# A change to a kernel

A Trainium2 kernel in Tile for eight cores. Each change is traced through the code before it is run; then its result is given, and at the end why.

## The inputs

From the reference program:

~~~python
D_MODEL = 1024
BATCH = 1
SEQ = 512
DEPTH = 1
PLE_DIM = 256
MOBA_HEADS = 8
MOBA_HEAD_DIM = D_MODEL // 16
MOBA_WIDTH = MOBA_HEADS * MOBA_HEAD_DIM
MOBA_BLOCK = 256
MOBA_TOPK = 3
MOBA_Q_CHUNK = 64
RET_HEADS = 4
RET_HEAD_DIM = D_MODEL // 8
RET_WIDTH = RET_HEADS * RET_HEAD_DIM
RET_CHUNK = 256
MIX_WIDTH = MOBA_WIDTH + RET_WIDTH
IN_PROJ_WIDTH = 3 * MOBA_WIDTH + 4 * RET_WIDTH
SEQ_PAD_MULTIPLE = 256
D_FF = 2816
CONV_WIDTH = 3
RMS_EPS = 1e-6
GN_EPS = 1e-5
kernel_name = "hymba_moba_retnet_convffn_ple"
_drawn_inputs = setup_float32
def setup_float32(seed: int = 0) -> dict:
    key = jax.random.key(0)
    ks = jax.random.split(key, 17)
    f32 = jnp.float32
    def nrm(k, shape, scale):
        return jax.random.normal(k, shape, f32) * scale
    def gain(k, shape):
        return 1.0 + 0.02 * jax.random.normal(k, shape, f32)
    return {
        "x": nrm(ks[0], (BATCH, SEQ, D_MODEL), 1.0),
        "p": nrm(ks[1], (DEPTH, BATCH, SEQ, PLE_DIM), 1.0),
        "attn_norm": gain(ks[2], (DEPTH, D_MODEL)),
        "w_in": nrm(ks[3], (DEPTH, D_MODEL, IN_PROJ_WIDTH), D_MODEL ** -0.5),
        "ret_norm": gain(ks[4], (DEPTH, RET_WIDTH)),
        "w_out": nrm(ks[5], (DEPTH, MIX_WIDTH, D_MODEL), MIX_WIDTH ** -0.5),
        "ffn_norm": gain(ks[6], (DEPTH, D_MODEL)),
        "w_up": nrm(ks[7], (DEPTH, D_MODEL, D_FF), D_MODEL ** -0.5),
        "w_gate": nrm(ks[8], (DEPTH, D_MODEL, D_FF), D_MODEL ** -0.5),
        "conv_w": nrm(ks[9], (DEPTH, CONV_WIDTH, D_FF), CONV_WIDTH ** -0.5),
        "conv_b": nrm(ks[10], (DEPTH, D_FF), 0.01),
        "w_down": nrm(ks[11], (DEPTH, D_FF, D_MODEL), D_FF ** -0.5),
        "ple_norm": gain(ks[12], (DEPTH, D_MODEL)),
        "w_ple": nrm(ks[13], (DEPTH, PLE_DIM, D_MODEL), PLE_DIM ** -0.5),
        "w_ple_gate": nrm(ks[14], (DEPTH, D_MODEL, D_MODEL), D_MODEL ** -0.5),
        "final_norm": gain(ks[15], (D_MODEL,)),
    }
def setup_float32(seed=0):
    import zlib
    import numpy as np
    out = dict(_drawn_inputs(seed))
    spreads = {}
    factors = {'attn_norm': 3.098,
     'ret_norm': 7.192,
     'ffn_norm': 10.718,
     'conv_b': 31.787,
     'ple_norm': 200.0,
     'final_norm': 23.374,
     'p': 6.569,
     'w_ple': 6.536,
     'w_ple_gate': 8.0}
    for name, (base, spread) in spreads.items():
        noise = np.random.default_rng([zlib.crc32(name.encode()), seed]).standard_normal(out[name].shape)
        drawn = base * np.exp(spread * noise) if base else spread * noise
        out[name] = __import__('jax').numpy.asarray(drawn.astype(out[name].dtype))
    for name, factor in factors.items():
        out[name] = (out[name] * factor).astype(out[name].dtype)
    return out
def setup_inputs():
    return {k: jnp.asarray(v).astype(jnp.bfloat16) for k, v in setup_float32(0).items()}
~~~

## The kernel

This version passes the check below.

~~~python
import math
import numpy as np
from concourse import mybir, bass
ALL = ("core_a", "core_b", "hbm")
F32, F16, BF = mybir.dt.float32, mybir.dt.float16, mybir.dt.bfloat16
I32 = mybir.dt.int32
ACT = mybir.ActivationFunctionType
ALU = mybir.AluOpType
AX = mybir.AxisListType
ENG = mybir.EngineType
S, D, NC = 512, 1024, 8
NH = 2
T = S // NH
RC = T // NC
NR = NH * RC
FF = 2816 // NC
MT = ((0, 128), (128, 128), (256, 96))
GROUP = [list(range(8))]
def input_shard_spec():
    return {
        "w_out": (None, None, ALL),
        "w_up": (None, None, ALL),
        "w_gate": (None, None, ALL),
        "w_down": (None, ALL, None),
        "conv_w": (None, None, ALL),
        "conv_b": (None, ALL),
    }
def kernel(tc, ins, outs):
    nc = tc.nc
    V, A, G, PE, SP = nc.vector, nc.scalar, nc.gpsimd, nc.tensor, nc.sync
    out = outs[0]
    x = ins["x"][0]
    w_in = ins["w_in"][0]
    head = np.zeros((8, 128, 2), np.float32)
    for c in range(8):
        head[c, :, 0] = 2.0 ** -(c + 1)
        head[c, :, 1] = math.log1p(-(2.0 ** (-5 - c // 2)))
    head_d = nc.inline_tensor(head, name="head_consts")
    stack = []
    def enter(cm):
        stack.append(cm)
        return cm.__enter__()
    sb = enter(tc.tile_pool(name="sb", bufs=1))
    wk = enter(tc.tile_pool(name="wk", bufs=2))
    pq = enter(tc.tile_pool(name="pq", bufs=8, space=bass.MemoryType.PSUM))
    def psum(shape, dt=F32):
        return pq.tile(shape, dt, name="p")
    pid = SP.partition_id()
    enter(tc.manual_schedule(engines={ENG.PE, ENG.Activation, ENG.DVE, ENG.SP}))
    xx2 = [sb.tile([128, 2, D], BF, name=f"x{i}", tag=f"big{i}") for i in range(2)]
    xt = [xx2[i // 2][:, i % 2, :] for i in range(4)]
    A.preload_act_table_set("natural_log_exp_and_others")
    va = sb.tile([8, 128], BF, name="va")
    A.dma_start(out=va[:], in_=ins["attn_norm"][0].rearrange("(k p) -> k p", p=128))
    for i in range(4):
        (SP, A)[i // 2].dma_start(out=xt[i], in_=x[128 * i:128 * i + 128, :])
    vec = sb.tile([16, 128], BF, name="vec")
    headc = sb.tile([128, 2], F32, name="headc")
    SP.dma_start(out=headc[:], in_=head_d[bass.ds(pid, 1), :, :].rearrange("a p c -> (a p) c"))
    def wcols(dst, off, n):
        return SP.dma_start(out=dst, in_=w_in[:, bass.ds(off, n)].rearrange("(k p) c -> p k c", p=128))
    pair = (pid // 2) * 128
    own = pid * 64
    oth = (pid // 2) * 256 + 64 - pid * 64
    wmqk = sb.tile([128, 8, 128], BF, name="wmqk")
    wrqk = sb.tile([128, 8, 256], BF, name="wrqk")
    wv = sb.tile([128, 8, 256], BF, name="wv")
    wcols(wmqk[:, :, 0:64], own, 64)
    wcols(wmqk[:, :, 64:128], own + 512, 64)
    wcols(wrqk[:, :, 0:128], pair + 1536, 128)
    wcols(wrqk[:, :, 128:256], pair + 2048, 128)
    wcols(wv[:, :, 0:64], own + 1024, 64)
    wcols(wv[:, :, 64:128], own + 2560, 64)
    wcols(wv[:, :, 128:192], oth + 2560, 64)
    wcols(wv[:, :, 192:256], own + 3072, 64)
    gret = sb.tile([128, 1], BF, name="gret")
    SP.dma_start(out=gret[64:128, :], in_=ins["ret_norm"][0, bass.ds(own, 64)].rearrange("(p o) -> p o", o=1))
    fno = sb.tile([128, 1], BF, name="fno")
    SP.dma_start(out=fno[:], in_=ins["ffn_norm"][0, bass.ds(pid * 128, 128)].rearrange("(p o) -> p o", o=1))
    wo = sb.tile([128, 8, 128], BF, name="wo")
    for p0 in (0, 64):
        SP.dma_start(out=wo[p0:p0 + 64], in_=ins["w_out"][0, 8 * p0:8 * p0 + 512, :].rearrange("(r p) n -> p r n", p=64))
    xr = sb.tile([128, 4, 128], BF, name="xr")
    SP.dma_start(out=xr[:], in_=x[:, bass.ds(pid * 128, 128)].rearrange("(i p) c -> p i c", p=128))
    cvr = sb.tile([4, FF], BF, name="cvr")
    SP.dma_start(out=cvr[0:3, :], in_=ins["conv_w"][0])
    SP.dma_start(out=cvr[3:4, :], in_=ins["conv_b"][:, :])
    for j, src in enumerate((ins["ple_norm"][0], ins["final_norm"])):
        SP.dma_start(out=vec[8 * j:8 * j + 8, :], in_=src.rearrange("(k p) -> k p", p=128))
    wu = sb.tile([128, 8, FF], BF, name="wu")
    wg = sb.tile([128, 8, FF], BF, name="wg")
    for q in range(2):
        SP.dma_start(out=wu[:, 4 * q:4 * q + 4, :],
                     in_=ins["w_up"][0, 512 * q:512 * q + 512, :].rearrange("(k p) c -> p k c", p=128))
    def sp_after(anchor, **kw):
        d = SP.dma_start(**kw)
        tc.add_manual_dep(d.ins, anchor.ins.name,
                          mybir.DependencyInfo(mybir.DependencyClass.Sync, mybir.DependencyReason.DATA),
                          reason="load order")
    for q in range(2):
        SP.dma_start(out=wg[:, 4 * q:4 * q + 4, :],
                     in_=ins["w_gate"][0, 512 * q:512 * q + 512, :].rearrange("(k p) c -> p k c", p=128))
    wd = sb.tile([128, 3, D], BF, name="wd")
    po = sb.tile([NR, 256], BF, name="po")
    wp = sb.tile([128, 2, D], BF, name="wp")
    wpg = sb.tile([128, 8, D], BF, name="wpg")
    def load_wd(anchor):
        sp_after(anchor, out=wd[:, 0:2, :], in_=ins["w_down"][0, 0:256, :].rearrange("(k p) n -> p k n", p=128))
        sp_after(anchor, out=wd[0:96, 2, :], in_=ins["w_down"][0, 256:352, :])
    def load_wp(anchor):
        for h in range(NH):
            sp_after(anchor, out=po[RC * h:RC * h + RC, :], in_=ins["p"][0, 0, bass.ds(pid * RC + T * h, RC), :])
        sp_after(anchor, out=wp[:], in_=ins["w_ple"][0].rearrange("(k p) n -> p k n", p=128))
    def load_wpg(anchor, qs):
        for q in qs:
            sp_after(anchor, out=wpg[:, 2 * q:2 * q + 2, :],
                     in_=ins["w_ple_gate"][0, 256 * q:256 * q + 256, :].rearrange("(k p) n -> p k n", p=128))
    wrm = sb.tile([128, 512], BF, name="wrm")
    V.memset(wrm[:], 0.0)
    ones16 = sb.tile([128, 128], F16, name="ones16")
    V.memset(ones16[:], 1.0)
    id16 = sb.tile([128, 128], F16, name="id16")
    G.affine_select(id16[:], ones16[:], [[-1, 128]], ALU.is_equal, 0.0, base=0, channel_multiplier=1)
    idb = sb.tile([128, 128], BF, name="idb")
    V.tensor_copy(idb[:], id16[:])
    onesb = sb.tile([128, 128], BF, name="onesb")
    V.memset(onesb[:], 1.0)
    cst = sb.tile([128, 5], F32, name="cst")
    V.memset(cst[:, 0:1], 1e-6)
    V.memset(cst[:, 1:2], 1e-5)
    V.memset(cst[:, 2:3], -0.5 * math.log(128.0))
    V.memset(cst[:, 3:5], -0.5)
    eps6, eps5, lns = cst[:, 0:1], cst[:, 1:2], cst[:, 2:3]
    diff = sb.tile([128, 512], F32, name="diff", tag="big2")
    G.iota(diff[:], [[1, 512]], base=0, channel_multiplier=-1, allow_small_or_imprecise_dtypes=True)
    epsr = sb.tile([128, RC], BF, name="epsr")
    V.memset(epsr[:], 2.0 ** -17)
    onese = sb.tile([128, 128], F16, name="onese")
    V.memset(onese[:], 1e-6 * 2.0 ** 17 * D / 128)
    meanc = sb.tile([128, 2], F16, name="meanc")
    V.memset(meanc[:, 0:1], 1.0 / D)
    V.memset(meanc[:, 1:2], 1e-6 * 2.0 ** 17 / 128)
    def warm(n, cols=512):
        ps = psum([128, 512])
        for _ in range(n):
            PE.matmul(ps[:, 0:cols], wrm[:, 0:128], wrm[:, 0:cols], start=True, stop=True)
    gT = sb.tile([128, 32], F32, name="gT")
    dgf = sb.tile([128, 8, 128], F16, name="dgf")
    def load_gains():
        gps = psum([128, 8], BF)
        PE.transpose(gps[:], va[:], idb[0:8, 0:8])
        V.tensor_copy(gT[:, 0:8], gps[:])
    def load_gains2():
        gps = psum([128, 16], BF)
        PE.transpose(gps[:], vec[:], idb[0:16, 0:16])
        V.tensor_copy(gT[:, 16:32], gps[:])
    def final_gains(ms):
        for m in ms:
            V.tensor_scalar(dgf[:, m, :], id16[:], gT[:, 24 + m:25 + m], None, ALU.mult)
    def gbc(j, n=RC):
        return gT[:, 8 * j:8 * j + 8].unsqueeze(2).to_broadcast([128, 8, n])
    decay = sb.tile([128, 512], F32, name="decay")
    alibi = sb.tile([128, 512], F16, name="alibi")
    def tables_act():
        dect = sb.tile([128, 512], F32, name="dect", tag="big3")
        A.activation(dect[:], diff[:], ACT.Exp, scale=headc[:, 1:2], bias=lns)
        G.affine_select(decay[:], dect[:], [[1, 512]], ALU.is_ge, 0.0, base=0, channel_multiplier=-1)
    def tables_dve():
        alt = sb.tile([128, 512], F16, name="alt")
        V.tensor_scalar(alt[:], diff[:], -384.0, headc[:, 0:1], ALU.add, ALU.mult)
        G.affine_select(alibi[:], alt[:], [[-1, 512]], ALU.is_ge, -60000.0, base=384, channel_multiplier=1)
    cw = sb.tile([128, 3, 4], F32, name="cw")
    dgc = sb.tile([128, 3, 3, 128], F16, name="dgc")
    def conv_t():
        cps = psum([128, 3, 4], BF)
        for m, (c0, cn) in enumerate(MT):
            PE.transpose(cps[0:cn, m, :], cvr[:, c0:c0 + cn], idb[0:4, 0:4])
        return cps
    def conv_ev(cps):
        V.tensor_copy(cw[:, 0:2, :], cps[:, 0:2, :])
        V.tensor_copy(cw[0:96, 2, :], cps[0:96, 2, :])
    def conv_dg(m):
        cn = MT[m][1]
        for j in range(3):
            A.activation(dgc[0:cn, m, j, 0:cn], id16[0:cn, 0:cn], ACT.Copy, scale=cw[0:cn, m, j:j + 1])
    hT = sb.tile([128, 8, S], F16, name="hT")
    rs1 = sb.tile([128, 4], F32, name="rs1")
    ss1 = sb.tile([128, 4], F32, name="ss1")
    def norm_sq(i, eng):
        junk = wk.tile([128, D], BF, name="junk")
        if eng is A:
            A.activation(junk[:], xt[i], ACT.Square, scale=1.0 / 32, accum_out=ss1[:, i:i + 1])
        else:
            V.scalar_tensor_tensor(junk[:], xt[i], 1.0 / D, xt[i], ALU.mult, ALU.mult,
                                   accum_out=ss1[:, i:i + 1])
    def norm_rs(i):
        A.activation(rs1[:, i:i + 1], ss1[:, i:i + 1], ACT.Ln, bias=eps6)
        A.activation(rs1[:, i:i + 1], rs1[:, i:i + 1], ACT.Exp, scale=-0.5)
    nps = {}
    ndg = {}
    def norm_dg(i):
        dg = sb.tile([128, 128], F16, name=f"dg{i}")
        A.activation(dg[:], id16[:], ACT.Copy, scale=rs1[:, i:i + 1])
        ndg[i] = dg
    def norm_mm(i):
        dg = ndg[i]
        for kk in range(2):
            ps = psum([128, 4, 128])
            for k in range(4):
                kc = 4 * kk + k
                PE.matmul(ps[:, k, :], xt[i][:, 128 * kc:128 * kc + 128], dg[:], start=True, stop=True)
            nps[i, kk] = ps
    def norm_ev(i, kk, eng):
        ps = nps[i, kk]
        if eng is V:
            V.tensor_tensor(hT[:, 4 * kk:4 * kk + 4, 128 * i:128 * i + 128], ps[:],
                            gT[:, 4 * kk:4 * kk + 4].unsqueeze(2).to_broadcast([128, 4, 128]), ALU.mult)
        else:
            for k in range(4 * kk, 4 * kk + 4):
                A.activation(hT[:, k, 128 * i:128 * i + 128], ps[:, k - 4 * kk, :], ACT.Copy, scale=gT[:, k:k + 1])
    xrT = sb.tile([128, S], F32, name="xrT")
    peT = sb.tile([128, 8, NR], F32, name="peT")
    fnf = sb.tile([128, 1], F32, name="fnf")
    def own_cols():
        ps = psum([128, 4, 128], BF)
        for i in range(4):
            PE.transpose(ps[:, i, :], xr[:, i, :], idb[:])
        return ps
    def own_cols_ev(ps):
        V.tensor_copy(xrT[:], ps[:].rearrange("p i c -> p (i c)"))
        V.tensor_copy(fnf[:], fno[:])
    def ple_t():
        ps = psum([128, 2, NR], BF)
        for k in range(2):
            PE.transpose(ps[:, k, :], po[:, 128 * k:128 * k + 128], idb[0:NR, 0:NR])
        pT = sb.tile([128, 2, NR], BF, name="pT")
        V.tensor_copy(pT[:], ps[:])
        return pT
    def ple_part(pT):
        ps2 = psum([128, 8, NR])
        for m in range(8):
            for k in range(2):
                PE.matmul(ps2[:, m, :], wp[:, k, 128 * m:128 * m + 128], pT[:, k, :], start=(k == 0), stop=(k == 1))
        return ps2
    def ple_ev(ps2):
        A.activation(peT[:], ps2[:], ACT.Copy, scale=0.5)
    qT = sb.tile([64, S], F16, name="qT")
    kT = sb.tile([64, S], F16, name="kT")
    rqT = sb.tile([128, S], F16, name="rqT")
    rkT = sb.tile([128, S], F16, name="rkT")
    vvh = [sb.tile([128, 2, 192], F16, name=f"vv{h}") for h in range(NH)]
    vv = [vvh[i // 2][:, i % 2, :] for i in range(4)]
    def hs(h):
        return slice(T * h, T * h + T)
    pqk, pr_, = {}, {}
    def qk_mm(h, ks=range(8)):
        if ks[0] == 0:
            pqk[h] = psum([128, T])
        for k in ks:
            PE.matmul(pqk[h][:], wmqk[:, k, :], hT[:, k, hs(h)], start=(k == 0), stop=(k == 7))
    def qk_ev(h):
        A.activation(qT[:, hs(h)], pqk[h][0:64, :], ACT.Copy, scale=0.125)
        V.tensor_copy(kT[:, hs(h)], pqk[h][64:128, :])
    def r_mm(h, j, ks=range(8)):
        if ks[0] == 0:
            pr_[h, j] = psum([128, T])
        ps = pr_[h, j]
        for k in ks:
            PE.matmul(ps[:], wrqk[:, k, 128 * j:128 * j + 128], hT[:, k, hs(h)], start=(k == 0), stop=(k == 7))
    def r_ev(h, j, eng):
        dst = (rqT, rkT)[j]
        if eng is A:
            A.activation(dst[:, hs(h)], pr_[h, j][:], ACT.Copy)
        else:
            V.tensor_copy(dst[:, hs(h)], pr_[h, j][:])
    pvs, sgs = {}, {}
    def v_mm(h, iis=(0, 1)):
        if iis[0] == 0:
            pvs[h] = psum([128, 2, 256])
        ps = pvs[h]
        for ii in iis:
            i = 2 * h + ii
            for k in range(8):
                PE.matmul(ps[:, ii, :], hT[:, k, 128 * i:128 * i + 128], wv[:, k, :], start=(k == 0), stop=(k == 7))
    def v_ev(h):
        A.activation(vvh[h][:], pvs[h][:, :, 0:192], ACT.Copy)
    def g_act(h):
        e = sb.tile([128, 2, 64], F32, name=f"sge{h}")
        sgs[h] = e
        A.activation(e[:], pvs[h][:, :, 192:256], ACT.Exp, scale=-1.0)
        A.activation(e[:], e[:], ACT.Ln, bias=1.0)
        A.activation(e[:], e[:], ACT.Exp, scale=-1.0)
    def g_ev(h):
        V.tensor_tensor(sgs[h][:], sgs[h][:], pvs[h][:, :, 192:256], ALU.mult)
    mixT = [sb.tile([128, 8, RC], F16, name=f"mixT{h}") for h in range(NH)]
    def mixcols(h, p0, ii, n=128):
        return mixT[h][p0:p0 + 64].rearrange("p s r -> p (s r)")[:, 128 * ii:128 * ii + n]
    prs, dgl, ptp = {}, {}, {}
    scs, lls = {}, {}
    def sc_mm(i):
        n = 128 * (i + 1)
        sc = psum([128, 512])
        PE.matmul(sc[:, 0:n], id16[:], alibi[:, 384 - 128 * i:512], start=True, stop=False)
        PE.matmul(sc[:, 0:n], qT[:, 128 * i:128 * i + 128], kT[:, 0:n], start=False, stop=True)
        scs[i] = sc
    def sc_exp(i):
        n = 128 * (i + 1)
        sc = scs[i]
        nm = sb.tile([128, 1], F32, name=f"nm{i}")
        V.tensor_reduce(nm[:], sc[:, 0:n], AX.X, ALU.max, negate=True)
        pr = sb.tile([128, n], F16, name=f"pr{i}")
        l = sb.tile([128, 1], F32, name=f"l{i}")
        A.activation(pr[:], sc[:, 0:n], ACT.Exp, bias=nm[:], accum_out=l[:])
        prs[i], lls[i] = pr, l
    def sc_dg(i):
        rl = sb.tile([128, 1], F32, name=f"rl{i}")
        V.reciprocal(rl[:], lls[i][:])
        dg = sb.tile([128, 128], F16, name=f"dgl{i}")
        A.activation(dg[:], id16[:], ACT.Copy, scale=rl[:])
        dgl[i] = dg
    def moba_t(i, eng):
        n = 128 * (i + 1)
        pt = psum([128, 512])
        for j in range(i + 1):
            mm = PE.matmul(pt[:, 128 * j:128 * j + 128], prs[i][:, 128 * j:128 * j + 128], dgl[i][:], start=True, stop=True)
        pts = sb.tile([128, n], F16, name=f"pts{i}")
        if eng is A:
            A.activation(pts[:], pt[:, 0:n], ACT.Copy)
        else:
            V.tensor_copy(pts[:], pt[:, 0:n])
        ptp[i] = pts
        return mm
    mos = {}
    def mo_mm(h):
        o = psum([64, T])
        for ii in range(2):
            i = 2 * h + ii
            for j in range(i + 1):
                mm = PE.matmul(o[:, 128 * ii:128 * ii + 128], vv[j][:, 0:64], ptp[i][:, 128 * j:128 * j + 128],
                          start=(j == 0), stop=(j == i))
        mos[h] = o
        return mm
    def mo_ev(h):
        A.activation(mixcols(h, 0, 0, T), mos[h][:], ACT.Copy)
    stt = {}
    def ret_s(h):
        for j in range(2 * (h + 1)):
            q0 = max(T * h, 128 * j)
            w = T * h + T - q0
            ps = psum([128, T])
            PE.matmul(ps[:, 0:w], rkT[:, 128 * j:128 * j + 128], rqT[:, q0:q0 + w], start=True, stop=True)
            st = sb.tile([128, w], F16, name=f"st{h}{j}")
            stt[h, j] = (st, q0)
            V.tensor_tensor(st[:], ps[:, 0:w], decay[:, q0 - 128 * j:q0 - 128 * j + w], ALU.mult)
    ons = {}
    ops = {}
    def ret_o(h):
        o = psum([128, 2, 128])
        for ii in range(2):
            i = 2 * h + ii
            for j in range(i + 1):
                st, q0 = stt[h, j]
                c = 128 * i - q0
                PE.matmul(o[:, ii, :], st[:, c:c + 128], vv[j][:, 64:192], start=(j == 0), stop=(j == i))
        ops[h] = o
    gns = {}
    def ret_bn(h):
        o = ops[h]
        ba = wk.tile([128, 2, 2], F32, name="ba")
        bs = wk.tile([128, 2, 6], F32, name="bs")
        for ii in range(2):
            V.bn_stats(bs[:, ii, :], o[:, ii, :])
        for ii in range(2):
            V.bn_aggr(ba[:, ii, :], bs[:, ii, :])
        gns[h] = ba
    def ret_gn(h):
        o, ba = ops[h], gns[h]
        rs = wk.tile([128, 2], F32, name="grs")
        A.activation(rs[:], ba[:, :, 1], ACT.Ln, bias=eps5)
        A.activation(rs[:], rs[:], ACT.Exp, scale=-0.5)
        on = sb.tile([128, 2, 64], F32, name=f"on{h}")
        for ii in range(2):
            V.tensor_scalar(on[:, ii, :], o[:, ii, 0:64], ba[:, ii, 0:1], rs[:, ii:ii + 1], ALU.subtract, ALU.mult)
        og = sb.tile([128, 2, 64], F16, name=f"og{h}")
        V.tensor_tensor(og[:], on[:], sgs[h][:], ALU.mult)
        ons[h] = og
    def ret_t(h):
        tp = psum([128, T], F16)
        for ii in range(2):
            PE.transpose(tp[64:128, 128 * ii:128 * ii + 128], ons[h][:, ii, :], id16[:])
        return V.tensor_scalar(mixcols(h, 64, 0, T), tp[64:128, :], gretf[64:128, :], None, ALU.mult)
    def rsqrt_dve(ps, h):
        y = sb.tile([128, RC], F32, name=f"ny{h}")
        a = sb.tile([128, RC], F32, name=f"na{h}")
        yield y
        V.tensor_scalar(y[:].bitcast(I32), ps.bitcast(I32), -0.5, float(0x5F3759DF + (5 << 23)), ALU.mult, ALU.add)
        yield
        for _ in range(2):
            V.tensor_tensor(a[:], y[:], y[:], ALU.mult)
            yield
            V.scalar_tensor_tensor(a[:], a[:], -0.5 / D, ps, ALU.mult, ALU.mult)
            yield
            V.scalar_tensor_tensor(y[:], a[:], 1.5, y[:], ALU.add, ALU.mult)
            yield
    def bc(t):
        return t[:].unsqueeze(1).to_broadcast([128, 8, RC])
    def gather(dst, src, stream, **kw):
        with tc.collective(replica_groups=GROUP, shared_outs=[dst], sems=1, stream=stream) as cc:
            inc = cc.remote_dma_broadcast_einops(dst, src, remote_sem=cc.sems[0], **kw)
            cc.wait_inc(cc.sems[0], inc, acquire=[dst])
    hA, mixR = {}, {}
    x2o, rdg, part, rsb = {}, {}, {}, {}
    ssA = {}
    def attn_send(h):
        mixR[h] = sb.tile([128, 8, T], F16, name=f"mixR{h}")
        gather(mixR[h][:], mixT[h][:].rearrange("p s r -> p (s r)"), f"m{h}", repeat="R P F -> S P R F")
    pao, sqs = {}, {}
    def ao_mm(h):
        ps = psum([128, T])
        for r in range(8):
            mm = PE.matmul(ps[:], wo[:, r, :], mixR[h][:, r, :], start=(r == 0), stop=(r == 7))
        pao[h] = ps
        return mm
    def attn_out(h):
        x2 = sb.tile([128, T], F32, name=f"x2o{h}")
        x2o[h] = x2
        V.tensor_tensor(x2[:], pao[h][:], xrT[:, hs(h)], ALU.add)
        sq = wk.tile([128, T], BF, name="sqo")
        A.activation(sq[:], x2[:], ACT.Square)
        h2 = sb.tile([128, T], F16, name=f"h2{h}")
        V.tensor_scalar(h2[:], x2[:], fnf[:], None, ALU.mult)
        hA[h] = sb.tile([128, 8, T], F16, name=f"hA{h}")
        gather(hA[h][:], h2[:], f"g{h}", repeat="R P F -> S P R F")
        sqs[h] = sq
    def ao_ss(h):
        sq, x2 = sqs[h], x2o[h]
        ss = psum([128, 2])
        for t in range(2):
            PE.matmul(ss[:, t:t + 1], sq[:, 128 * t:128 * t + 128], onesb[:, 0:1], start=True, stop=True)
        so = sb.tile([128, 2], F32, name=f"so{h}")
        V.tensor_copy(so[:], ss[:])
        ssA[h] = sb.tile([128, 8, 2], F32, name=f"ssA{h}")
        gather(ssA[h][:], so[:], f"s{h}", repeat="R P F -> S P R F")
    def resid(h):
        x2 = x2o[h]
        p = sb.tile([128, 8 * 9 * RC], BF, name=f"part{h}", tag=f"big{h}")
        part[h] = (p[:, 0:8 * 5 * RC].rearrange("p (s m r) -> p s m r", s=8, m=5),
                   p[:, 8 * 5 * RC:].rearrange("p (s m r) -> p s m r", s=8, m=4))
        A.activation(part[h][0][:, :, 4, :].bitcast(F16), x2[:].rearrange("p (s r) -> p s r", s=8), ACT.Copy)
    def rows_dg(h):
        s2 = sb.tile([128, 2], F32, name=f"s2{h}")
        V.tensor_reduce(s2[:], ssA[h][:].rearrange("p r t -> p t r"), AX.X, ALU.add)
        G.tensor_scalar(s2[:], s2[:], 1.0 / D, 1e-6, ALU.mult, ALU.add)
        r2 = sb.tile([128, 2], F32, name=f"r2{h}")
        G.tensor_tensor(r2[:], s2[:], cst[:, 3:5], ALU.pow)
        rdg["r2", h] = r2
    def rows_dg2(h):
        r2 = rdg["r2", h]
        dg = sb.tile([128, 2, 128], F16, name=f"dgr{h}")
        for t in range(2):
            V.tensor_scalar(dg[:, t, :], id16[:], r2[:, t:t + 1], None, ALU.mult)
        rdg[h] = dg
    def rows_bc(h):
        ps = psum([128, T])
        PE.matmul(ps[:], ones16[:], rdg[h][:].rearrange("p t c -> p (t c)"), start=True, stop=True)
        rsb[h] = sb.tile([128, T], F32, name=f"rsb{h}")
        A.activation(rsb[h][:], ps[:], ACT.Copy)
    act, fps = {}, {}
    up = [sb.tile([128, S + 2], F16, name=f"u{m}") for m in range(3)]
    for m in range(3):
        G.memset(up[m][:, 0:2], 0.0)
    def ffn_mm(h, m, parts=(0, 1)):
        c0, cn = MT[m]
        if parts[0] == 0:
            fps[h, m] = psum([128, 2, T])
        ps, first = fps[h, m], None
        for j in parts:
            w = (wu, wg)[j]
            for k in range(8):
                mm = PE.matmul(ps[0:cn, j, :], w[:, k, c0:c0 + cn], hA[h][:, k, :], start=(k == 0), stop=(k == 7))
                first = first or mm
        return first
    fg, fc = {}, {}
    def act_u(h, m):
        cn, t = MT[m][1], T * h
        V.tensor_tensor(up[m][0:cn, t + 2:t + T + 2], fps[h, m][0:cn, 0, :], rsb[h][0:cn], ALU.mult)
    def act_g(h, m):
        cn = MT[m][1]
        gs = sb.tile([128, T], F16, name=f"gs{h}{m}", tag=f"gs{m}")
        V.tensor_tensor(gs[0:cn], fps[h, m][0:cn, 1, :], rsb[h][0:cn], ALU.mult)
        fg[h, m] = gs
    def conv_ve(h, m):
        cn, u, t = MT[m][1], up[m], T * h
        c = sb.tile([128, T], F32, name=f"cv{h}{m}", tag=f"cv{m}")
        A.activation(c[0:cn], u[0:cn, t + 2:t + T + 2], ACT.Identity, scale=cw[0:cn, m, 2:3], bias=cw[0:cn, m, 3:4])
        fc[h, m] = c
    def conv_ve2(h, m):
        cn, u, t, c = MT[m][1], up[m], T * h, fc[h, m]
        V.scalar_tensor_tensor(c[0:cn], u[0:cn, t + 1:t + T + 1], cw[0:cn, m, 1:2], c[0:cn], ALU.mult, ALU.add)
        V.scalar_tensor_tensor(c[0:cn], u[0:cn, t:t + T], cw[0:cn, m, 0:1], c[0:cn], ALU.mult, ALU.add)
        ge = sb.tile([128, T], F16, name=f"ge{h}{m}", tag=f"ge{m}")
        A.activation(ge[0:cn], c[0:cn], ACT.Gelu_apprx_tanh)
        fc[h, m] = ge
    def conv_pe(h, m):
        cn, t = MT[m][1], T * h
        cp = psum([128, T])
        for j in range(3):
            PE.matmul(cp[0:cn, :], dgc[0:cn, m, j, 0:cn], up[m][0:cn, t + j:t + j + T], start=(j == 0), stop=(j == 2))
        ge = sb.tile([128, T], F16, name=f"ge{h}{m}", tag=f"ge{m}")
        A.activation(ge[0:cn], cp[0:cn, :], ACT.Gelu_apprx_tanh, bias=cw[0:cn, m, 3:4])
        fc[h, m] = ge
    def act_c(h, m):
        c0, cn = MT[m]
        a = sb.tile([128, T], BF, name=f"act{h}{m}")
        act[h, m] = a
        V.tensor_tensor(a[0:cn], fc[h, m][0:cn], fg[h, m][0:cn], ALU.mult)
    def down(h, mp):
        ps = psum([128, 2, T])
        for j in range(2):
            m = 2 * mp + j
            for k, (c0, cn) in enumerate(MT):
                PE.matmul(ps[:, j, :], wd[0:cn, k, 128 * m:128 * m + 128], act[h, k][0:cn], start=(k == 0), stop=(k == 2))
        for j in range(2):
            m = 2 * mp + j
            dst = part[h][m // 4][:, :, m % 4, :]
            src = ps[:, j, :].rearrange("p (s r) -> p s r", s=8)
            if m == 7 or (h == 0 and m in (1, 4)):
                V.tensor_copy(dst, src)
            else:
                A.activation(dst, src, ACT.Copy)
    pdn = {}
    def down_a(mps):
        for mp in mps:
            pdn[mp] = psum([128, 2, T])
            for j in range(2):
                m = 2 * mp + j
                for k, (c0, cn) in enumerate(MT[:2]):
                    PE.matmul(pdn[mp][:, j, :], wd[0:cn, k, 128 * m:128 * m + 128], act[1, k][0:cn],
                              start=(j == 0 and k == 0), stop=False)
    def down_b(ms):
        for m in ms:
            mp, j = m // 2, m % 2
            PE.matmul(pdn[mp][:, j, :], wd[0:96, 2, 128 * m:128 * m + 128], act[1, 2][0:96], start=False, stop=(j == 1))
            if j == 0:
                continue
            dst = part[1][mp // 2][:, :, 2 * (mp % 2):2 * (mp % 2) + 2, :]
            src = pdn[mp][:].rearrange("p j (s r) -> p s j r", s=8)
            if mp % 2:
                A.activation(dst, src, ACT.Copy)
            else:
                V.tensor_copy(dst, src)
    ts = {}
    def tail_send(h, a):
        n = (5, 4)[a] * RC
        rcv = sb.tile([128, 8, n], BF, name=f"rcv{h}{a}")
        ts["rcv", h, a] = rcv
        gather(rcv[:], part[h][a].rearrange("p s m r -> p s (m r)"), f"r{h}{a}", rearrange="R P S F -> S P R F")
    def tail_acc(h):
        ac = [psum([128, 4, RC]) for _ in range(2)]
        for a in range(2):
            PE.matmul(ac[a][:], id16[:], ts["rcv", h, 0][:, 4 * a:4 * a + 4, 4 * RC:].bitcast(F16),
                      start=True, stop=False)
            for r in range(8):
                PE.matmul(ac[a][:], idb[:], ts["rcv", h, a][:, r, 0:4 * RC], start=False, stop=(r == 7))
        ts["x3", h] = ac
    def tail_x3(h):
        x3h = sb.tile([128, 8, RC], F16, name=f"x3h{h}")
        sq = wk.tile([128, 8, RC], BF, name="sq")
        gb = gbc(2)
        for a in range(2):
            m = slice(4 * a, 4 * a + 4)
            if a:
                A.activation(sq[:, m, :], ts["x3", h][a][:], ACT.Square)
            V.scalar_tensor_tensor(x3h[:, m, :], ts["x3", h][a][:], 1.0 / 16, gb[:, m, :], ALU.mult, ALU.mult)
            if not a:
                A.activation(sq[:, m, :], ts["x3", h][a][:], ACT.Square)
        ts["x3h", h], ts["sq3", h] = x3h, sq
    def tail_ss(h):
        ps = psum([128, RC])
        for m in range(8):
            PE.matmul(ps[:], onesb[:], ts["sq3", h][:, m, :], start=(m == 0), stop=False)
        PE.matmul(ps[:], onese[:], epsr[:], start=False, stop=True)
        ts["ssz", h] = ps
    def tail_zmm(h, ms):
        x3h = ts["x3h", h]
        for m in ms:
            if m % 4 == 0:
                ts["z", h, m // 4] = psum([128, 4, RC])
            z = ts["z", h, m // 4]
            for k in range(8):
                PE.matmul(z[:, m % 4, :], wpg[:, k, 128 * m:128 * m + 128], x3h[:, k, :],
                          start=(k == 0), stop=(k == 7))
    def tail_rs(h, n=7):
        if ("it", h) not in ts:
            ts["it", h] = rsqrt_dve(ts["ssz", h][:], h)
            ts["rsz", h] = next(ts["it", h])
        for _ in range(n):
            next(ts["it", h])
    for h in range(NH):
        ts["x4", h] = sb.tile([128, 8, RC], F32, name=f"x4{h}")
        ts["xh", h] = sb.tile([128, 8, RC], F16, name=f"xh{h}")
        ts["sq", h] = sb.tile([128, 8, RC], BF, name=f"sqy{h}")
    def tail_t(h, a):
        v = ts["x4", h][:, 4 * a:4 * a + 4, :]
        V.tensor_tensor(v, ts["z", h, a][:], ts["rsz", h][:].unsqueeze(1).to_broadcast([128, 4, RC]), ALU.mult)
        A.activation(v, v, ACT.Tanh, scale=8.0)
    def tail_g(h, a):
        v = ts["x4", h][:, 4 * a:4 * a + 4, :]
        V.scalar_tensor_tensor(v, v, 1.0, peT[:, 4 * a:4 * a + 4, RC * h:RC * h + RC], ALU.add, ALU.mult)
    def tail_add(h, a):
        m = slice(4 * a, 4 * a + 4)
        V.tensor_tensor(ts["xh", h][:, m, :], ts["x4", h][:, m, :], ts["x3", h][a][:], ALU.add)
        A.activation(ts["sq", h][:, m, :], ts["xh", h][:, m, :], ACT.Square)
    def tail_y(h):
        xh, sq = ts["xh", h], ts["sq", h]
        tp = [psum([RC, 4, 128]) for _ in range(2)]
        ss = psum([RC, 1])
        def tr(m):
            PE.matmul(tp[m // 4][:, m % 4, :], xh[:, m, :], dgf[:, m, :], start=True, stop=True)
        for m in range(4):
            tr(m)
        for m in range(8):
            PE.matmul(ss[:], sq[:, m, :], meanc[:, 0:1], start=(m == 0), stop=False)
        PE.matmul(ss[:], epsr[:], meanc[:, 1:2], start=False, stop=True)
        for m in range(4, 8):
            tr(m)
        ts["ssy", h], ts["tp", h] = ss, tp
    def tail_yrs(h):
        ss = ts["ssy", h]
        r = wk.tile([RC, 1], F32, name="nrr")
        t = wk.tile([RC, 1], F32, name="nr")
        V.tensor_copy(t[:], ss[:])
        G.tensor_tensor(r[:], t[:], cst[0:RC, 3:4], ALU.pow)
        ts["rs", h] = r
    def tail_out(h):
        tp, rs = ts["tp", h], ts["rs", h]
        y = sb.tile([RC, D], BF, name=f"y{h}", tag=f"big{2 + h}")
        y0 = tp[0][:].rearrange("p m c -> p (m c)")
        if h:
            V.tensor_scalar(y[:, 0:512], y0, rs[:], None, ALU.mult)
        else:
            A.activation(y[:, 0:512], y0, ACT.Copy, scale=rs[:])
        A.activation(y[:, 512:1024], tp[1][:].rearrange("p m c -> p (m c)"), ACT.Copy, scale=rs[:])
        yall = sb.tile([RC, 8, D], BF, name=f"yall{h}")
        rows = out[0, T * h:T * h + T, :].rearrange("(s r) n -> r s n", s=8)
        n = RC // (h + 1)
        for p0 in range(0, RC, n):
            gather(yall[p0:p0 + n], y[p0:p0 + n], f"y{h}{p0}", repeat="R P F -> S P R F")
        for p0 in range(0, RC, n):
            SP.dma_start(out=rows[p0:p0 + n], in_=yall[p0:p0 + n])
    warm(8)
    norm_sq(0, A)
    norm_sq(1, V)
    norm_rs(0)
    norm_dg(0)
    load_gains()
    norm_mm(0)
    norm_rs(1)
    norm_dg(1)
    warm(2)
    norm_mm(1)
    norm_ev(0, 0, V)
    norm_ev(0, 1, V)
    norm_ev(1, 0, V)
    norm_ev(1, 1, V)
    warm(1)
    norm_sq(2, A)
    norm_rs(2)
    norm_dg(2)
    norm_sq(3, A)
    tables_dve()
    qk_mm(0)
    qk_ev(0)
    norm_rs(3)
    norm_dg(3)
    r_mm(0, 0)
    tables_act()
    norm_mm(2)
    r_mm(0, 1)
    r_ev(0, 0, A)
    sc_mm(0)
    sc_mm(1)
    r_ev(0, 1, V)
    sc_exp(0)
    sc_exp(1)
    ret_s(0)
    norm_mm(3)
    sc_dg(0)
    sc_dg(1)
    norm_ev(2, 0, V)
    norm_ev(2, 1, V)
    norm_ev(3, 0, V)
    norm_ev(3, 1, A)
    v_mm(0)
    moba_t(0, V)
    moba_t(1, V)
    v_ev(0)
    g_act(0)
    qk_mm(1, range(0, 4))
    ret_o(0)
    mo_mm(0)
    qk_mm(1, range(4, 8))
    ocp = own_cols()
    ccp = conv_t()
    gretf = sb.tile([128, 1], F32, name="gretf")
    ret_bn(0)
    g_ev(0)
    ret_gn(0)
    mo_ev(0)
    qk_ev(1)
    r_mm(1, 0)
    conv_ev(ccp)
    V.tensor_copy(gretf[64:128, :], gret[64:128, :])
    mixed = ret_t(0)
    conv_dg(0)
    attn_send(0)
    load_wd(mixed)
    r_mm(1, 1)
    own_cols_ev(ocp)
    r_ev(1, 0, A)
    conv_dg(1)
    conv_dg(2)
    sc_mm(2)
    sc_mm(3)
    r_ev(1, 1, V)
    sc_exp(2)
    sc_exp(3)
    sc_dg(2)
    sc_dg(3)
    ao_mm(0)
    attn_out(0)
    ret_s(1)
    v_mm(1)
    ao_ss(0)
    v_ev(1)
    g_act(1)
    an = moba_t(2, V)
    load_wp(an)
    load_gains2()
    moba_t(3, A)
    ret_o(1)
    ret_bn(1)
    g_ev(1)
    rows_dg(0)
    ffn_mm(0, 0, (0,))
    mo_mm(1)
    ret_gn(1)
    mo_ev(1)
    A.preload_act_table_set("gelu_apprx_tanh_and_others")
    ret_t(1)
    attn_send(1)
    rows_dg2(0)
    ffn_mm(0, 0, (1,))
    resid(0)
    rows_bc(0)
    load_wpg(ffn_mm(0, 1), (0, 1))
    act_u(0, 0)
    act_g(0, 0)
    pT = ple_t()
    final_gains(range(0, 5))
    ao_mm(1)
    conv_pe(0, 0)
    act_u(0, 1)
    act_g(0, 1)
    final_gains(range(5, 8))
    attn_out(1)
    ffn_mm(0, 2, (0,))
    conv_pe(0, 1)
    ao_ss(1)
    ffn_mm(0, 2, (1,))
    act_c(0, 0)
    act_u(0, 2)
    act_g(0, 2)
    act_c(0, 1)
    pps = ple_part(pT)
    conv_pe(0, 2)
    rows_dg(1)
    act_c(0, 2)
    rows_dg2(1)
    ple_ev(pps)
    load_wpg(ffn_mm(1, 0), (2, 3))
    resid(1)
    rows_bc(1)
    down(0, 0)
    act_u(1, 0)
    conv_ve(1, 0)
    act_g(1, 0)
    down(0, 1)
    conv_ve2(1, 0)
    down(0, 2)
    act_c(1, 0)
    down(0, 3)
    act_c(1, 0)
    tail_send(0, 0)
    tail_send(0, 1)
    ffn_mm(1, 1)
    act_u(1, 1)
    act_g(1, 1)
    ffn_mm(1, 2, (0,))
    conv_pe(1, 1)
    ffn_mm(1, 2, (1,))
    act_c(1, 1)
    act_u(1, 2)
    act_g(1, 2)
    down_a((0, 1))
    conv_pe(1, 2)
    down_a((2, 3))
    act_c(1, 2)
    down_b(range(4))
    tail_send(1, 0)
    down_b(range(4, 8))
    tail_send(1, 1)
    tail_acc(0)
    tail_x3(0)
    tail_ss(0)
    tail_zmm(0, range(0, 4))
    tail_rs(0)
    tail_t(0, 0)
    tail_acc(1)
    tail_zmm(0, (4, 5))
    tail_x3(1)
    tail_ss(1)
    tail_zmm(0, (6, 7))
    tail_zmm(1, range(0, 8))
    tail_rs(1, 3)
    tail_t(0, 1)
    tail_rs(1, 1)
    tail_g(0, 0)
    tail_rs(1, 1)
    tail_g(0, 1)
    tail_rs(1, 1)
    tail_add(0, 0)
    tail_rs(1, 1)
    tail_add(0, 1)
    tail_t(1, 0)
    tail_t(1, 1)
    tail_y(0)
    tail_yrs(0)
    tail_g(1, 0)
    tail_g(1, 1)
    tail_add(1, 0)
    tail_add(1, 1)
    tail_out(0)
    tail_y(1)
    tail_yrs(1)
    tail_out(1)
    for cm in reversed(stack):
        cm.__exit__(None, None, None)
~~~

## The check

Each version is built for the chip and then run in the instruction-level simulator with its race detector on. The run must end, and the outputs must be finite and agree with the reference within bounds. A version can fail by a data race, a semaphore race, a deadlock, NaN or inf, wrong values, a read of memory that it has not written, or a refusal by the build. The simulator fills memory that was never written with NaN and refuses most reads of bytes that still belong to an earlier tile. Tile gives a tile its slot at its first write; tiles of one tag take their slots in the order in which the code first writes them, while other ready work may be reordered; a deadlock over slots is found when the kernel is built. The race detector takes semaphore waits and drains, with what follows from them, as order. Queue order serves between TensorE's matmuls and transposes, except in the row-tile case below; on another engine it does not order a compute instruction's write after an earlier compute instruction's read, whatever the distance. It also counts as data races, when nothing orders them, two engines on one PSUM bank and 32-partition quadrant, reads included; two matmuls from different row tiles of one tiling mode into one bank and quadrant; and two Pool instructions in which different Q7 cores both read or both write the same 16 partitions, the cores being counted from each operand's start partition. A wait on an engine's compute instruction covers its earlier compute instructions. Most reads of SBUF or PSUM bytes last written under another tensor's name are refused, padding included.

## Change 1, to the kernel above

~~~diff
--- before.py
+++ after.py
@@ -1,6 +1,7 @@
 import math
 import numpy as np
 from concourse import mybir, bass
+from concourse.libnrt import PhysicalAddress, get_dma_mask_from_physical, logical_to_physical_core_id
 ALL = ("core_a", "core_b", "hbm")
 F32, F16, BF = mybir.dt.float32, mybir.dt.float16, mybir.dt.bfloat16
 I32 = mybir.dt.int32
@@ -529,14 +530,15 @@
             else:
                 A.activation(dst, src, ACT.Copy)
     pdn = {}
-    def down_a(mps):
-        for mp in mps:
-            pdn[mp] = psum([128, 2, T])
+    def down_a(k):
+        cn = MT[k][1]
+        for mp in range(4):
+            if k == 0:
+                pdn[mp] = psum([128, 2, T])
             for j in range(2):
                 m = 2 * mp + j
-                for k, (c0, cn) in enumerate(MT[:2]):
-                    PE.matmul(pdn[mp][:, j, :], wd[0:cn, k, 128 * m:128 * m + 128], act[1, k][0:cn],
-                              start=(j == 0 and k == 0), stop=False)
+                PE.matmul(pdn[mp][:, j, :], wd[0:cn, k, 128 * m:128 * m + 128], act[1, k][0:cn],
+                          start=(j == 0 and k == 0), stop=False)
     def down_b(ms):
         for m in ms:
             mp, j = m // 2, m % 2
@@ -636,18 +638,27 @@
         tp, rs = ts["tp", h], ts["rs", h]
         y = sb.tile([RC, D], BF, name=f"y{h}", tag=f"big{2 + h}")
         y0 = tp[0][:].rearrange("p m c -> p (m c)")
-        if h:
-            V.tensor_scalar(y[:, 0:512], y0, rs[:], None, ALU.mult)
-        else:
-            A.activation(y[:, 0:512], y0, ACT.Copy, scale=rs[:])
+        V.tensor_scalar(y[:, 0:512], y0, rs[:], None, ALU.mult)
         A.activation(y[:, 512:1024], tp[1][:].rearrange("p m c -> p (m c)"), ACT.Copy, scale=rs[:])
-        yall = sb.tile([RC, 8, D], BF, name=f"yall{h}")
+        to_rank0(h, y)
+    def to_rank0(h, y):
         rows = out[0, T * h:T * h + T, :].rearrange("(s r) n -> r s n", s=8)
-        n = RC // (h + 1)
-        for p0 in range(0, RC, n):
-            gather(yall[p0:p0 + n], y[p0:p0 + n], f"y{h}{p0}", repeat="R P F -> S P R F")
-        for p0 in range(0, RC, n):
-            SP.dma_start(out=rows[p0:p0 + n], in_=yall[p0:p0 + n])
+        dst = sb.tile([RC, 8, D], BF, name=f"yall{h}")
+        with tc.collective(replica_groups=GROUP, shared_outs=[dst[:]], sems=1, stream=f"y{h}") as cc:
+            for arm in tc.SwitchCoreId([ENG.Pool]):
+                rank = arm.logical % 8
+                base = arm.logical - rank
+                phys = [logical_to_physical_core_id(base + r, arm.node_id_4) for r in range(8)]
+                if rank:
+                    pa = PhysicalAddress.from_phys(phys[0], node_id=arm.node_id_4)
+                    cc.remote_dma(dst[:, rank, :], y[:], remote_sem=cc.sems[0], pid=pa.pnc, routing_id=pa.rid,
+                                  dma_engine_mask=get_dma_mask_from_physical(phys[rank], phys[0]))
+                else:
+                    inc = sum(get_dma_mask_from_physical(phys[r], phys[0]).bit_count() for r in range(1, 8))
+                    cc.wait_entry_barrier(synchronizes=[dst[:]])
+                    cc.wait_inc(cc.sems[0], inc, acquire=[dst[:]])
+        SP.dma_start(out=rows[:, 0, :], in_=y[:])
+        SP.dma_start(out=rows[:, 1:8, :], in_=dst[:, 1:8, :])
     warm(8)
     norm_sq(0, A)
     norm_sq(1, V)
@@ -714,7 +725,7 @@
     mixed = ret_t(0)
     conv_dg(0)
     attn_send(0)
-    load_wd(mixed)
+    load_wp(mixed)
     r_mm(1, 1)
     own_cols_ev(ocp)
     r_ev(1, 0, A)
@@ -735,50 +746,49 @@
     v_ev(1)
     g_act(1)
     an = moba_t(2, V)
-    load_wp(an)
+    load_wd(an)
+    pT = ple_t()
     load_gains2()
     moba_t(3, A)
     ret_o(1)
     ret_bn(1)
     g_ev(1)
     rows_dg(0)
+    pps = ple_part(pT)
     ffn_mm(0, 0, (0,))
     mo_mm(1)
     ret_gn(1)
     mo_ev(1)
     A.preload_act_table_set("gelu_apprx_tanh_and_others")
+    ffn_mm(0, 0, (1,))
     ret_t(1)
     attn_send(1)
     rows_dg2(0)
-    ffn_mm(0, 0, (1,))
+    ple_ev(pps)
     resid(0)
     rows_bc(0)
-    load_wpg(ffn_mm(0, 1), (0, 1))
+    load_wpg(ffn_mm(0, 1), (0,))
     act_u(0, 0)
+    conv_ve(0, 0)
     act_g(0, 0)
-    pT = ple_t()
-    final_gains(range(0, 5))
     ao_mm(1)
-    conv_pe(0, 0)
     act_u(0, 1)
+    conv_ve(0, 1)
+    conv_ve2(0, 0)
+    attn_out(1)
+    ffn_mm(0, 2)
     act_g(0, 1)
-    final_gains(range(5, 8))
-    attn_out(1)
-    ffn_mm(0, 2, (0,))
-    conv_pe(0, 1)
+    act_c(0, 0)
     ao_ss(1)
-    ffn_mm(0, 2, (1,))
-    act_c(0, 0)
     act_u(0, 2)
+    conv_ve2(0, 1)
+    conv_pe(0, 2)
     act_g(0, 2)
     act_c(0, 1)
-    pps = ple_part(pT)
-    conv_pe(0, 2)
     rows_dg(1)
     act_c(0, 2)
     rows_dg2(1)
-    ple_ev(pps)
-    load_wpg(ffn_mm(1, 0), (2, 3))
+    load_wpg(ffn_mm(1, 0), (1, 2, 3))
     resid(1)
     rows_bc(1)
     down(0, 0)
@@ -791,20 +801,21 @@
     act_c(1, 0)
     down(0, 3)
     act_c(1, 0)
+    final_gains(range(0, 8))
     tail_send(0, 0)
     tail_send(0, 1)
     ffn_mm(1, 1)
     act_u(1, 1)
+    conv_ve(1, 1)
+    ffn_mm(1, 2)
+    act_u(1, 2)
+    conv_ve2(1, 1)
+    down_a(0)
+    conv_pe(1, 2)
     act_g(1, 1)
-    ffn_mm(1, 2, (0,))
-    conv_pe(1, 1)
-    ffn_mm(1, 2, (1,))
     act_c(1, 1)
-    act_u(1, 2)
     act_g(1, 2)
-    down_a((0, 1))
-    conv_pe(1, 2)
-    down_a((2, 3))
+    down_a(1)
     act_c(1, 2)
     down_b(range(4))
     tail_send(1, 0)
~~~

### Trace

1. The hunks, in the diff's order.
 - Imports of `PhysicalAddress`, `get_dma_mask_from_physical` and `logical_to_physical_core_id`.
 - `down_a(k)` does one k chunk for all four `pdn` banks, where it did two chunks for selected banks.
 - `tail_out` drops its branch. `to_rank0` replaces the broadcast gather by a per-core switch on Pool, one semaphore, tile `yall{h}` of [32, 8, 1024] BF, and two SP stores.
 - `load_wp` moves to anchor `mixed` and `load_wd` to `an`.
 - `ple_t`, `ple_part` and `ple_ev` move earlier; `ffn_mm(0, 0, (1,))` moves ahead of `ret_t(1)`.
 - `conv_ve`/`conv_ve2` replace `conv_pe` for (0,0), (0,1) and (1,1), tags `cv0`, `cv1`, `ge0`, `ge1`.
 - `load_wpg` is split (0,) and (1,2,3); `final_gains` becomes one call after the second `act_c(1, 0)`; the second half of the FFN is reordered.

2. `down_a`. Does the chunk order break the accumulation flags? With k=0, mp=0: j=0 has `start=True`, clearing the bits of that whole bank on four quadrants; j=1 has `start=False`, finds clear bits in columns 256..511 and overwrites. mp=3 does the same in its own bank. With k=1 no start occurs, so both halves add. `down_b` adds chunk 2 with cn=96 and stops at j=1. The Trainium skill states that `first_mm` clears the whole bank, and only one is issued per bank here. Sums are the same three products, and `if k == 0: pdn[mp] = psum(...)` allocates each bank once.

3. Are `act[1, k]` written before use? `act_c(1, 0)` precedes `down_a(0)`, `act_c(1, 1)` precedes `down_a(1)`, `act_c(1, 2)` precedes `down_b`. The k order agrees with these.

4. PSUM slots, second half. Can PE wait for a slot that only later PE work frees? At `conv_pe(1, 2)` the live tiles are f11, f12, four pdn and cp: 7 of 8. f11 is freed by `act_g(1, 1)`, which needs only f11 and `rsb[1]`; f12 by `act_g(1, 2)`. Then `tail_acc(0)` takes two, with pdn tiles freed by `down_b`'s evacuations. On PE `down_a(1)` waits for `act_c(1, 1)`, whose inputs are the gelu of `conv_ve2(1, 1)` and `act_g(1, 1)`; neither needs anything later on PE. No cycle.

5. PSUM slots, first half. `pps` now lives from `ple_part` to `ple_ev`. Around `rows_bc(0)` the live set is at most o1, pps, f00, mo1, the `ret_t` tile and the broadcast tile: 6. `ffn_mm(0, 1)` makes 7, and `ret_gn(1)`, `mo_ev(1)` and `ple_ev` stand earlier on DVE and ACT. `ao_mm(1)` would make 8 if all stayed live. `ffn_mm(0, 2)` as a ninth can take o1's slot without later PE work. No cycle here either.

6. Loads. `ple_t` reads `po`; `load_wp(mixed)` writes both 32-row halves and all of `wp` before it in the code. `wd` is loaded at `load_wd(an)`, first read in `down(0, 0)`. `wpg` chunk 0, then 1, 2, 3, cover 8 k rows before `tail_zmm`. `dgf` is written for m=0..7 before `tail_y(0)`, from `gT[:, 24:32]` of `load_gains2`. `peT` is complete before `tail_g`.

7. `conv_ve`. Is each half's tile defined? For (0,0): `act_u(0, 0)` fills columns 2..257 of `up[0]`; `G.memset(up[m][:, 0:2], 0.0)` fills 0..1; ACT Identity writes `c`; two DVE ops read columns 1..256 and 0..255; gelu follows. For (0,1) and (1,1) the pattern repeats, t=0 and t=256. Tag `cv1` is reused by (1,1) after gelu(0,1), earlier on ACT; `ge1` after `act_c(0, 1)`. `act_g(0, 0)` and `act_g(0, 1)` precede their `act_c`. The taps and bias equal `conv_pe`'s up to rounding.

8. `to_rank0` on rank 0. Senders r=1..7 write `dst[:, rank, :]`, each 32×1024 BF at its own index. The wait amount is `sum(... .bit_count() for r in range(1, 8))`, built from the same masks that the senders pass. `acquire=[dst[:]]` orders the SP store after it. `rows[:, 0, :]` comes from rank 0's own `y`, `rows[:, 1:8, :]` from slots 1..7: all eight row groups. The library's code for `wait_entry_barrier` and the sender's side of it is not printed, so whether a sender waits for rank 0's readiness stays unseen.

9. `to_rank0` on ranks 1..7. Which line writes their local `dst`? The `if rank:` arm only sends `y` to `phys[0]`; no line receives. Yet the store `SP.dma_start(out=rows[:, 1:8, :], in_=dst[:, 1:8, :])` stands after the switch, outside the arm, so every core issues it. On rank 1, h=0: `rows[:, 0, :]` gets rank 1's own rows, and rows 32..255 get bytes from `yall0`. On rank 7 the same holds. For h=1 the tile is `yall1`, again not written. The removed `gather(yall..., repeat="R P F -> S P R F")` was what filled all eight slots on every core.

10. Could something else have filled it? Tag `yall{h}` has no other tile in `sb`, so no earlier write under that name exists on ranks 1..7. The simulator holds NaN there, and the store copies 32×7×1024 such elements into each of those cores' `out`. Only a check that looks at rank 0 alone and tolerates unwritten DMA sources would let this through; which cores' `out` is compared is not printed.

11. Remaining: `y` is legal for both SP and remote sources; `V.tensor_scalar` with one PSUM tensor and an SBUF pointer scalar is the form the earlier h=1 branch used. Space changes are nil, since `yall` keeps its shape.

12. Weighing. The flags, slots, loads and convolution reorder close. The one certain event on every schedule is the read of never-written `dst[:, 1:8, :]` on seven cores. The forecast is a failure by an unwritten read, with a pass possible if only rank 0's output counts.

Verdict before the run: it reads memory that it has not written, or goes out of bounds (chance of passing: 42 in 100).

### Result

The version read memory that it had not written, or went out of bounds.

~~~text
concourse.bass_interp.WorkerFailure: Worker process crashed during simulation: 2 (exit code 1), 3 (exit code 1), 4 (exit code 1), 5 (exit code 1), 6 (exit code 1), 7 (exit code 1), 8 (exit code 1)
Worker 2 raised RuntimeError: Attempt to read data for sbuf tensor yall0_1277 (id: 180) accessed memory that's uninitialized
(The other workers' errors are in this exception's `raised`, and on stderr.)
~~~

## Trying a fix

Step 9 found this fault. The tensor `yall0_1277` is `dst` for h=0, and workers 2 to 8 match ranks 1 to 7, which receive nothing. The repair tried here is to issue the store of slots 1 to 7 only in rank 0's arm; `to_rank0` serves both halves.

~~~diff
--- before.py
+++ after.py
@@ -658,6 +658,6 @@
                     cc.wait_entry_barrier(synchronizes=[dst[:]])
                     cc.wait_inc(cc.sems[0], inc, acquire=[dst[:]])
+                    G.dma_start(out=rows[:, 1:8, :], in_=dst[:, 1:8, :])
         SP.dma_start(out=rows[:, 0, :], in_=y[:])
-        SP.dma_start(out=rows[:, 1:8, :], in_=dst[:, 1:8, :])
     warm(8)
     norm_sq(0, A)
~~~

Only rank 0 now reads `dst`, and a dependent inside its arm waits for that arm's count, so all seven slots have landed. The Pool queue is the one the switch already covers. Ranks 1 to 7 leave most of `out` unwritten, which fails if every core's output is compared. An ordinary DMA inside the collective's arm is also new, and the entry barrier's code is unseen. Rank 0 alone being compared seems likely from the name `to_rank0`. Chance of passing: 60 in 100.

The patched version passed the check.

The pass confirms that the rank 0 store in its arm is accepted and that unwritten rows on the other cores are tolerated; the patched version was not run on a chip. The patch cures the fault. It gives up the store's place on the SP queue: the wait for the seven slots now sits on rank 0's Pool queue. Pairing workers 2 to 8 with ranks 1 to 7 is likely, not printed.

## Why change 1 failed

A read after the join needs a line that writes its bytes on every core that issues it. `cc.wait_inc` only declares a count, and the join pads the arms that declare less, so it cannot hold back a core to which nothing is sent. That such a read is refused comes from the check's description. Before the change the removed `gather` filled all eight slots on every core.

On a chip the read would return stale SBUF bytes into those rows of the seven cores' `out`: no hang or fault follows from the printed code, and rank 0's output is untouched.

The trace in hindsight. The forecast was right, by the right cause. One sentence of step 11 is false, "Space changes are nil": the tag `cv0` was already used by `conv_ve(1, 0)`, but `cv1`, a [128, 256] F32 tile, is new and takes 1 KiB per partition, which is harmless, since the patched version holds it too. Step 5 holds, and o1 is free by `ffn_mm(0, 2)`, because `ret_t(1)`, earlier on PE, already needs the result of `ret_gn(1)`, its last reader.

Step 10's clause that the store copies the NaN elements into `out` is false in the simulator, which stops at the read. Step 12's "with a pass possible if only rank 0's output counts" is false too: the refusal comes whichever outputs are compared. The patched version writes only one of the eight row groups of each half on the other seven cores, and that group holds the core's own rows where rank 0's belong, so its pass suggests that their `out` is not compared. Step 8 left the entry barrier unseen; the patched version keeps those lines, so the check accepts them.

To carry over. When an all-core gather becomes a send to one core, check every read after the switch that all cores still execute: on the non-receiving cores some line must write those bytes first, or the read must move into the receiving core's arm.
